# A change to a kernel

A Trainium2 kernel in Tile. Each change is traced through the code before it is run; then its result is given, and at the end why.

## The inputs

From the reference program:

~~~python
D_MODEL = 1024
BATCH = 1
SEQ = 512
DEPTH = 1
PLE_DIM = 256
ML_HEADS = 4
ML_DQK = 128
ML_DV = 256
ML_CONV = 4
ML_CHUNK = 64
SW_Q_HEADS = 16
SW_KV_HEADS = 4
SW_HEAD_DIM = 64
SW_WINDOW = 128
D_FF = 4 * D_MODEL
EPS = 1e-6
ML_QK_W = ML_HEADS * ML_DQK
ML_V_W = ML_HEADS * ML_DV
SW_Q_W = SW_Q_HEADS * SW_HEAD_DIM
SW_KV_W = SW_KV_HEADS * SW_HEAD_DIM
SPLIT_SIZES = (2 * ML_QK_W, ML_V_W, ML_V_W, 2 * ML_HEADS, SW_Q_W, SW_KV_W, SW_KV_W, D_MODEL, D_MODEL)
N_IN = sum(SPLIT_SIZES)
kernel_name = "hybrid_mlstm_swa_sink_parallel_block"
_drawn_inputs = setup_inputs
def setup_inputs(seed: int = 0) -> dict:
    key = jax.random.key(seed)
    ks = jax.random.split(key, 20)
    f32 = jnp.float32
    nrm = lambda k, shape, s: jax.random.normal(k, shape, f32) * s
    gain = lambda k, shape: 1.0 + 0.05 * jax.random.normal(k, shape, f32)
    b_if = jnp.concatenate([
        0.1 * jax.random.normal(ks[3], (DEPTH, ML_HEADS), f32),
        3.0 + 0.5 * jax.random.normal(ks[4], (DEPTH, ML_HEADS), f32),
    ], axis=-1)
    return {
        "x": jax.random.normal(ks[0], (BATCH, SEQ, D_MODEL), f32),
        "p": jax.random.normal(ks[1], (DEPTH, BATCH, SEQ, PLE_DIM), f32),
        "norm_mix_g": gain(ks[2], (DEPTH, D_MODEL)),
        "w_in": nrm(ks[5], (DEPTH, D_MODEL, N_IN), D_MODEL ** -0.5),
        "conv_qk": nrm(ks[6], (DEPTH, ML_CONV, 2 * ML_QK_W), ML_CONV ** -0.5),
        "b_if": b_if,
        "mlstm_norm_g": gain(ks[7], (DEPTH, ML_V_W)),
        "sinks": nrm(ks[8], (DEPTH, SW_Q_HEADS), 0.5),
        "w_branch_a": nrm(ks[9], (DEPTH, ML_V_W, D_MODEL), ML_V_W ** -0.5),
        "w_branch_b": nrm(ks[10], (DEPTH, SW_Q_W, D_MODEL), SW_Q_W ** -0.5),
        "w_out": nrm(ks[11], (DEPTH, D_MODEL, D_MODEL), D_MODEL ** -0.5),
        "norm_mlp_g": gain(ks[12], (DEPTH, D_MODEL)),
        "w_up": nrm(ks[13], (DEPTH, D_MODEL, D_FF), D_MODEL ** -0.5),
        "w_down": nrm(ks[14], (DEPTH, D_FF, D_MODEL), D_FF ** -0.5),
        "norm_ple_g": gain(ks[15], (DEPTH, D_MODEL)),
        "w_ple_gate": nrm(ks[16], (DEPTH, D_MODEL, D_MODEL), D_MODEL ** -0.5),
        "w_ple_proj": nrm(ks[17], (DEPTH, PLE_DIM, D_MODEL), PLE_DIM ** -0.5),
        "final_norm_g": gain(ks[18], (D_MODEL,)),
    }
def setup_inputs(seed=0):
    import zlib
    import numpy as np
    out = dict(_drawn_inputs(seed))
    spreads = {}
    factors = {'mlstm_norm_g': 3.946, 'sinks': 24.968, 'norm_ple_g': 26.211}
    for name, (base, spread) in spreads.items():
        noise = np.random.default_rng([zlib.crc32(name.encode()), seed]).standard_normal(out[name].shape)
        drawn = base * np.exp(spread * noise) if base else spread * noise
        out[name] = __import__('jax').numpy.asarray(drawn.astype(out[name].dtype))
    for name, factor in factors.items():
        out[name] = (out[name] * factor).astype(out[name].dtype)
    return out
~~~

## The kernel

This version passes the check below. Parts that the changes do not touch are left out, as marked.

~~~python
from contextlib import ExitStack
import numpy as np
import concourse.bass as bass
import concourse.tile as tile
from concourse import mybir
from concourse._compat import with_exitstack
from concourse.masks import make_identity
F32 = mybir.dt.float32
F32R = mybir.dt.float32r
AF = mybir.ActivationFunctionType
ALU = mybir.AluOpType
AX = mybir.AxisListType
P = 128
S = 512
D = 1024
NT = S // P
KT = D // P
EPS = 1e-6
# ... lines 19 to 21 left out
DFF = 4096
PLE = 256
NACT = 34
WB = 4
WRB = 4
LOOK = 2
LMB = 4
class Plan:
    def __init__(self, tc):
        self.tc, self.tasks, self.at, self.end = tc, [], {}, {}
    def add(self, engine, cost, emit, after=(), late=0.15):
        self.tasks.append((engine, cost, emit, list(after), late))
        return len(self.tasks) - 1
    def last(self, engine):
        return [i for i, t in enumerate(self.tasks) if t[0] == engine][-1:]
    def run(self):
        n = len(self.tasks)
        then = [[] for _ in range(n)]
        for i, t in enumerate(self.tasks):
            for d in t[3]:
                then[d].append(i)
        due, at = [0.0] * n, 0.0
        for i, t in enumerate(self.tasks):
            due[i] = at if t[0] == "PE" else 1e9
# ... lines 46 to 53 stand in the diff
            del ready[i]
            for ins in emit():
                self.tc.keep_in_program_order(ins)
                self.end[engine] = ins.ins
            if engine != "none":
                open_[engine] = begin + cost
# ... lines 60 to 66 stand in the diff
def block_kernel(
    ctx: ExitStack,
    tc: tile.TileContext,
    x: bass.AP,
    p: bass.AP,
    w_qkml: bass.AP,
    w_vml: bass.AP,
    w_o: bass.AP,
    w_vsif: bass.AP,
    w_qsw: bass.AP,
    w_ksw: bass.AP,
    w_ga: bass.AP,
    w_gb: bass.AP,
    w_a: bass.AP,
    w_b: bass.AP,
    w_out: bass.AP,
    w_up: bass.AP,
    w_upb: bass.AP,
    w_down: bass.AP,
    w_pg: bass.AP,
    w_pp: bass.AP,
    g_mix: bass.AP,
    g_ml: bass.AP,
    g_mlp: bass.AP,
# ... lines 91 to 96 left out
):
    nc = tc.nc
    V, A, G, T = nc.vector, nc.scalar, nc.gpsimd, nc.tensor
    def pool(stack, name, **kw):
        return stack.enter_context(tc.tile_pool(name=name, bufs=1, reuse_waits="tile", **kw))
# ... lines 102 to 107 left out
    tp_ = pool(ctx, "tk", side="right")
    c1 = pool(st_s, "c1", side="right")
    sp = pool(st_s, "sp", side="right")
    pp = pool(st_p, "pp", space=PSUM)
    n_names = [0]
    def nm(s):
        n_names[0] += 1
        return f"{s}_{n_names[0]}"
    def ps_g():
        return pp.tile([P, 512], F32, tag="g", bufs=2, name=nm("psg"))
    def ps_t():
        return pp.tile([P, 512], F32, tag="t", bufs=2, name=nm("pst"))
    def ps_a():
        return pp.tile([P, 1024], F32, tag="a", bufs=2, name=nm("psa"))
# ... lines 122 to 130 left out
    def big_hl(n):
        hl = [bp.tile([P, KT, 512], F32R, tag="big", bufs=2, name=nm(n)) for _ in range(2)]
# ... lines 133 to 137 left out
    def small(n, w, bufs=4):
        return cp.tile([P, w], F32, tag=f"{n}{w}", bufs=bufs, name=nm(n))
    def r32(t):
        return t.bitcast(F32)
    last_low = [None]
    def split(dst, src, scale=None):
        if scale is None:
            A.copy(dst[0], src)
            last_low[0] = V.tensor_sub(dst[1], src, r32(dst[0]))
        else:
            done = A.activation(dst[0], src, AF.Copy, scale=scale)
            V.scalar_tensor_tensor(dst[1], src, scale, r32(dst[0]), ALU.mult, ALU.subtract)
            return done
    def split_by_transfer(dst, src):
        A.copy(dst[0], src)
        A.activation(dst[1], src, AF.Copy, scale=-1.0)
        return nc.gpsimd.dma_start(out=r32(dst[1]), in_=src, accum_op=ALU.add)
    def load_raw(src, n):
        raw = wp.tile([P, 1024], F32, tag="wr", bufs=WRB, name=nm("wr"))
        nc.sync.dma_start(out=raw[:, :n], in_=src)
        return raw
    def load_w(src, n, dims, raw=None, cast=False):
        if raw is None:
            raw = load_raw(src, n)
# ... lines 162 to 168 left out
    def pairs(a, b):
        return [(a[0], b[0]), (a[0], b[1]), (a[1], b[0])]
    last_mm = [None]
    def chain(ps, ops, first, last, parts=False):
        for i, (l, r) in enumerate(ops):
            last_mm[0] = T.matmul(ps, l, r, start=first and i == 0, stop=last and i == len(ops) - 1, skip_group_check=parts)
    def quads(src, tags):
        t = []
        for i in range(len(tags)):
            if tags[i] == "wr":
                raw = wp.tile([P, 1024], F32, tag="wr", bufs=WRB, name=nm("wr"))
            else:
                raw = sp.tile([P, 1024], F32, tag=tags[i], bufs=LMB if tags[i] == "lm" else 2, name=nm("wq"))
# ... lines 182 to 184 left out
    def mm_T(ps, w, acts, first=True, last=True):
        ops = []
        for k in range(len(acts)):
            ops += pairs([q[:, k, :] for q in w], acts[k])
        chain(ps, ops, first, last)
    def mm_tok(ps, w, acts, m, first=True, last=True):
        ops = []
# ... lines 192 to 211 left out
    def cols(src, n, name, pool=cp):
# ... lines 213 to 224 left out
        for t, src in zip(early[k], (p, w_pp[0])):
# ... lines 226 to 249 left out
    def stir(n, bank=0):
# ... lines 251 to 268 left out
    def early_part(k):
        parts = []
        for i, t in enumerate(early[k]):
            hl = act_hl("eh")
# ... lines 273 to 283 left out
    e1, _ = early_part(1)
# ... lines 285 to 297 left out
    def norm(m):
        xn = tok_scratch("xn")
        ss = small("ss", 1)
        A.activation(xn, xt[m], AF.Square, accum_out=ss)
        rs = rstd_of(ss, D)
        for c in range(2):
            o = slice(c * 512, (c + 1) * 512)
            done = V.scalar_tensor_tensor(xn[:, o], xt[m][:, o], rs, gmix[:, o], ALU.mult, ALU.mult)
        return xn, done.ins
    turned = [None]
    def columns(m, xn):
# ... lines 309 to 316 left out
        for k in range(0, KT, n):
            dst = [t[:, k : k + n, m * P : (m + 1) * P] for t in h2]
            src = (ps if m % 2 else halves[k // 4]).rearrange("p (k c) -> p k c", k=n)
# ... lines 320 to 328 left out
        hl = [wp.tile([P, 1024], F32R, tag=t, bufs=WB, name=nm(t))[:, : n * 264] for t in ("wh", "wl")]
# ... lines 330 to 350 left out
        xn2, _ = norm(2)
# ... lines 352 to 361 left out
        ps = ps_g()
# ... lines 363 to 368 left out
    def proj_T(wd, i, bank=ps_g):
        ps = bank()
# ... lines 371 to 376 left out
        hi, lo = [r32(t[:, :, :P]) for t in h2]
# ... lines 378 to 383 left out
    A11, A12, A22 = h_part(1, 1), h_part(1, 2), h_part(2, 2)
# ... lines 385 to 393 left out
        for kh in range(2):
# ... lines 395 to 398 left out
    s1, s1h = h_sum("s1", hf_part(2, 1), hf_part(2, 2), ALU.add)
    s2, s2h = h_sum("s2", s1h, hf_part(1, 1), ALU.subtract)
    S2 = h_split(s2)
    S1 = h_split(s1)
# ... lines 403 to 408 left out
        ps = ps_t()
        mm_T(ps, load_w(w_ksw[i], KT * P, KT) if i else wk0, hT)
        both = [act_r("kk"), act_r("kk")]
# ... lines 412 to 422 left out
        ps = proj_T(w_qsw, i)
# ... lines 424 to 430 left out
    S3, S4 = [], []
    def late_sums():
        s4, _ = h_sum("s4", hf_part(1, 2), s2h, ALU.subtract)
        s3, _ = h_sum("s3", hf_part(1, 1), hf_part(2, 1), ALU.subtract)
# ... lines 435 to 437 left out
    def seven(form, prod, X, Y, Z, b, post, own_first=False, sums_late=False):
        b11, b12, b21, b22 = b
# ... lines 440 to 455 left out
        own = last_mm[0].ins
# ... lines 457 to 490 left out
        X, Y, Z = [b[:, :512], b[:, 512:]], [ps_t(), ps_t()], [ps_g(), ps_g()]
        def prod(ps, f, w, kh, first, last=False):
            for t in range(2):
                ops = []
                for k in range(2):
                    ops += pairs([h[:, t * P : (t + 1) * P] for h in f[2 * kh + k]], [h[:, k, :] for h in w])
                chain(ps[t], ops, first and kh == 0, last and kh == 1, True)
        seven(lambda r: load_w(None, 1024, 2, r), prod, X, Y, Z, [raws[2 * i : 2 * i + 2] for i in range(4)], post, own_first, sums_late)
    def post_by_tokens(done):
        keep = {}
# ... lines 501 to 518 left out
        two = lambda t: t.rearrange("p (h d) -> p h d", h=2)
# ... lines 520 to 535 left out
    def row(n):
        return c1.tile([P, 512], F32, tag="row", bufs=NH, name=nm(n))
# ... lines 538 to 556 left out
        A.activation(lf, lf, AF.Exp, scale=-1.0)
        A.activation(lf, lf, AF.Ln, bias=1.0)
# ... lines 559 to 575 left out
        A.activation(em, mst, AF.Exp, scale=-1.0)
# ... lines 577 to 593 left out
    def gate_proj(wd, beside={}):
# ... lines 595 to 601 left out
            def prod(ps, f, w, _, first, last=False):
                for t in range(2):
                    ops = []
                    for k in range(4):
                        ops += pairs([h[:, k, t * P : (t + 1) * P] for h in w], f[k])
                    chain(ps[:, t, :] if ps is X else ps[t], ops, first, last, True)
            def both(op, o, ps, *k):
                if ps is X:
                    op(o, ps, *k)
                else:
                    for t in range(2):
                        op(o[:, t, :], ps[t], *[a[:, t, :] for a in k])
# ... lines 614 to 645 left out
        ps = proj_T(w_qkml, i)
        acc = act_f("acc")
        A.activation(acc, ps, AF.Copy, scale=cw[:, i * 4 + 3 : i * 4 + 4])
# ... lines 649 to 661 left out
        k0 = max(n - 1, 0) * P
# ... lines 663 to 680 left out
        V.tensor_reduce(mx, lm3, AX.X, ALU.max, negate=True)
# ... lines 682 to 715 left out
        sums = {n: swa_sum(kp, terms[n]) for n in reversed(ns)}
# ... lines 717 to 763 left out
    def ml_decay(h):
# ... lines 765 to 774 left out
        for s in range(NT):
            for t in range(s, NT):
                src = dg if t == s else pr
# ... lines 778 to 784 left out
    def ml_scores(h):
        two, one = ps_a(), ps_t()
        psc = [two[:, :512], two[:, 512:896], one[:, :256], one[:, 256:]]
        q, k = qk[h], qk[4 + h]
        for s in range(NT):
            n0 = min(s, 2) * P
            ops = pairs([t[:, s * P : (s + 1) * P] for t in k], [t[:, n0:] for t in q])
# ... lines 792 to 794 left out
        hl = []
# ... lines 796 to 801 left out
    def ml_out(h):
# ... lines 803 to 805 left out
        for half in (1, 0):
            pn = ps_a().rearrange("p (n c) -> p n c", n=2)
            for t in (2 * half, 2 * half + 1):
                for s in range(t + 1):
                    hi, lo = [q[:, (t - s) * P : (t - s + 1) * P] for q in wT[s]]
# ... lines 811 to 835 left out
    t2 = [None] * 8
    def branch_b(i):
        ps = ps_g()
        mm_T(ps, load_w(w_b[i], KT * P, KT, cast=True), yb)
        t2[i] = act_f("gb")
        V.tensor_mul(t2[i], ps, gate_of(gbd, i))
    def ya_of(h):
        both = ps_a() if h % 2 else None
# ... lines 844 to 860 left out
        for _ in range(1 if h else 2):
# ... lines 862 to 881 left out
    def merge(i):
        ps = ps_t() if i == KT - 1 else ps_g()
# ... lines 884 to 887 left out
        if i % 2 == 0:
            t = act_r("mg")
            own = [t[:, :256], t[:, 256:]]
            split(own, sg[:, 256:])
            F11.append(own)
        else:
            own = act_hl("mg")
# ... lines 895 to 898 left out
    def merge_sums(even, odd):
# ... lines 900 to 906 left out
        def parts(two, src):
            hl = act_hl("ms")
# ... lines 909 to 913 left out
    xk = [tk("xk")[:, :D] for _ in range(NT)]
# ... lines 915 to 919 left out
                t = wp.tile([P, 1024], F32, tag="wr", bufs=WRB, name=nm("wr"))
# ... lines 921 to 943 left out
    def ps_g():
        return pp.tile([P, 512], F32, tag="g", bufs=2, name=nm("psg"))
    def columns_of(dst, k, g):
        ps = pair()[:, 0, :]
# ... lines 948 to 950 left out
    def two_columns_of(dst, k, g):
        ps = pair()
        for c in range(2):
            for m in range(NT):
                T.transpose(ps[:, c, m * P : (m + 1) * P], xk[m][:, (k + c) * P : (k + c + 1) * P], ident)
        return [split(dst[k + c], ps[:, c, :], g[:, k + c : k + c + 1]) for c in range(2)][1]
    def up_w(f):
        return load_w(w_up[f], KT * P, KT)
    x1b = [t.rearrange("p k c -> p (k c)") for t in big_hl("x1")[0]]
    X1 = [[t[:, j * 1792 : (j + 1) * 1792] for t in x1b] for j in range(2)]
    def x1_of(k):
        return [t[:, k % 2 * 512 : (k % 2 + 1) * 512] for t in X1[k // 2]]
    def out_proj():
        b11, b12, b21, b22 = b_out
        X = [ps_g(), ps_g()]
        Y, Z = [[t[:, 0, :], t[:, 1, :]] for t in (pair(), pair())]
        def form(raw):
            return load_w(None, 1024, 2, raw)
        def half(ps, f, w, kh, first, last):
            for t in range(2):
                ops = []
                for k in range(2):
                    ops += pairs([h[:, t * P : (t + 1) * P] for h in f[2 * kh + k]], [h[:, k, :] for h in w])
                chain(ps[t], ops, first and kh == 0, last and kh == 1, True)
        def prod(ps, f, b, first, last):
            for kh in range(2):
                half(ps, f, form(b[kh]), kh, first, last)
        def part_of(r, c, t):
            return xk[t + (2 if r == 1 else 0)][:, (c - 1) * 512 : c * 512]
        def acc(ps, r, c):
            for t in range(2):
                o = part_of(r, c, t)
                V.tensor_add(o, ps[t], o)
        prod(X, F11, b11, True, False)
        q1 = [act_f("q1") for _ in range(2)]
        for t in range(2):
            copied = A.copy(q1[t], X[t])
        with tc.issue_after(copied.ins):
            later()
        for r, c in ((2, 1), (2, 2), (1, 2)):
            for t in range(2):
                nc.gpsimd.dma_start(out=part_of(r, c, t), in_=q1[t], accum_op=ALU.add)
        for kh in range(2):
            V.tensor_add(b11[kh], b12[kh], b11[kh])
        prod(X, F12, b21, False, True)
        acc(X, 1, 1)
        with tc.issue_after(last_mm[0].ins):
            prod(Z, G2, b11, True, False)
        acc(Z, 2, 1)
        prod(Y, G3, b12, True, False)
        acc(Y, 2, 2)
        for kh in range(2):
            V.tensor_sub(b21[kh], b21[kh], b11[kh])
            V.tensor_sub(b11[kh], b22[kh], b11[kh])
        prod(Z, G1, b11, False, False)
        acc(Z, 2, 2)
        prod(Y, F22, b21, False, True)
        acc(Y, 2, 1)
        half(Z, G4, form(b22[0]), 0, False, False)
        two_columns_of([x1_of(k) for k in range(4)], 0, gmlp)
# ... lines 1011 to 1027 stand in the diff
    st_m, st_n = ExitStack(), ExitStack()
    np_ = pool(st_n, "np")
# ... lines 1030 to 1071 stand in the diff
    def load_raw_to(t, src):
        nc.sync.dma_start(out=t, in_=src)
        return t
    def wr():
        return wp.tile([P, 1024], F32, tag="wr", bufs=WRB, name=nm("wr"))
    def new_uf():
# ... lines 1078 to 1125 stand in the diff
        parts = []
        def high():
            parts.extend(wp.tile([P, 1024], F32R, tag=t, bufs=WB, name=nm(t)) for t in ("wh", "wl"))
            return [A.copy(parts[0], slots[user])]
        def low():
            return [V.tensor_sub(parts[1], slots[user], r32(parts[0]))]
        free = [forms[-WB]["use"]] if len(forms) >= WB else []
        h = plan.add("ACT", HI, high, deps + free + [w["hi"] for w in forms[-1:]])
        lo = plan.add("DVE", LO, low, [h] + free)
# ... lines 1135 to 1146 stand in the diff
    def sca(cost, op, deps):
        return plan.add("ACT", cost, lambda: [op()], deps)
    done_with = {}
# ... lines 1150 to 1155 stand in the diff
        tag = "wr" if i % 2 == 0 else "wd"
        name = [(i, n) for n in ("b11", "b21", "b12", "b22")]
        l11, l21, l12, l22 = [load(tag, w_upb[4 * i - 8 + n], u) for u, n in zip(name, (0, 2, 1, 3))]
        b11, b21, b12, b22 = name
        keep = {}
        def half(ps):
            return ps[:, :, :256]
        def two(t):
            return t.rearrange("p (a b) -> p a b", a=2)
        def fs():
            return keep["fs"]
        def begin():
            keep["fs"], hl = F(), new_uf()
            uf_of[i] = hl
        def prod(ps, b, user, deps, first, last, more=([], [])):
            w = form(user, 4, deps)
            def side(t):
                def emit(got):
                    ops = []
                    for j in range(4):
                        ops += pairs([h[:, j, t * P : (t + 1) * P] for h in got], x1_block(j, b))
# ... lines 1177 to 1193 stand in the diff
            else:
                read = dep = [vec(0.61, lambda: V.tensor_add(two(keep[k]), half(ps), two(keep[k])), dep)]
                dep = [sca(0.55, lambda: A.activation(keep[k], keep[k], AF.Relu), dep)]
            made = sca(0.55, lambda: A.activation(flat(fs()[:, slot : slot + 1]), keep[k], AF.Square), dep + done_with.get("F", []))
            done_with[k] = [made]
            return read, made
        def part(b, dep):
            o = {A11: 1, A22: 2, A12: 3}[b]
            return split_tasks(
                lambda: [t[:, b * 512 : (b + 1) * 512] for t in uf_of[i]], lambda: flat(fs()[:, o : o + 1]), 512, [dep]
# ... lines 1204 to 1211 stand in the diff
        t4 = vec(LO, lambda: V.tensor_sub(slots[b21], slots[b21], slots[b11]), [t2, w2["lo"]])
        t1 = vec(LO, lambda: V.tensor_sub(slots[b11], slots[b22], slots[b11]), [t4, w6["lo"]])
        read, c11 = result(1, Y, [w2["use"], k1, begun_set], "k1")
        done_with[id(Y)] = read
        a11 = part(A11, c11)
        w5 = prod(Z, S1, b11, [t1], True, False, (done_with.get(id(Z), []), []))
        k2 = kept("k2", X, w6["use"], done_with.get("k2", []))
        w7 = prod(X, S3, b12, [t3], False, False, ([k2], []))
        k5 = kept("k5", Z, w5["use"], done_with.get("k5", []))
        w3 = prod(Z, S4, b22, [l22], False, True, ([k5], []))
        read, c22 = result(2, X, [w7["use"], k5], "k5")
        a22 = part(A22, c22)
        w4 = prod(X, A22, b21, [t4], False, True, (read, []))
        read, c12 = result(3, Z, [w3["use"], k2], "k2")
        done_with[id(Z)] = read
# ... lines 1227 to 1237 stand in the diff
            slots["last", l] = [w["lo"]]
        slots["last", l22].append(t1)
        ready[i] = {A11: a11, A12: a12, A22: a22, S1: last, S2: last, S3: last, S4: last}
    G1_ = []
    uf_of = {}
    def down(q, ready):
        names = ("b11", "b21", "b12", "b22")
        src = {
            (n, kh): ("wr" if i < 2 else "wd", w_down[q * 8 + 4 * kh + (0, 2, 1, 3)[i]], (q, n, kh, "d"))
            for i, n in enumerate(names)
            for kh in range(2)
        }
        ld = {k: load(*v) for k, v in src.items()}
        raw = lambda n, kh: slots[q, n, kh, "d"]
        X, Y, Z = role
        Gb = G1_
        if q == 3:
            Y = Gb
        def prod(ps, a, user, kh, deps, first, last, more=([], [])):
            w = form((q, user, kh, "d"), 2, deps)
            def side(t):
                def emit(got):
                    ops = []
                    for k in range(2):
                        o = a * 512 + k * 256 + t * P
# ... lines 1263 to 1269 stand in the diff
        def acc(ps, toks, n, deps):
            def one(t):
# ... lines 1272 to 1311 stand in the diff
    def ple_rows():
        ep = scratch[0]
        t = load_raw(p, 1024)
# ... lines 1315 to 1326 stand in the diff
        down(q, ready)
    plan.run()
    for engine in ("SP", "ACT"):
        ctx.enter_context(tc.issue_after(plan.end[engine]))
    st_m.close()
    scratch = [pool(st_n, "ep")]
    pT = ple_rows()
    wp1 = load_w(w_pp[1], 2 * 512, 2)
    st_n.close()
    tp = pool(ctx, "tp")
    pe = [tp.tile([P, D], F32, name=nm("pe")) for _ in range(NT)]
    gfin = tp.tile([P, D], F32, name="gfin")
    nc.sync.dma_start(out=gfin, in_=g_fin.broadcast_to([P, D]))
    glast = tp.tile([P, D], F32, name="glast")
    for m in range(NT):
        nc.gpsimd.dma_start(out=pe[m][:, :512], in_=ped[:, m, :])
    def ple(m):
        ps = ps_g()
        mm_tok(ps, wp1, pT, m)
        return A.copy(pe[m][:, 512:], ps)
    x2b, x2 = big_hl("x2")
    turned_2 = []
    for k in range(0, KT, 2):
        evicted = two_columns_of(x2, k, gple)
        turned_2.append(evicted.ins)
# ... lines 1352 to 1355 left out
    fs = cp.tile([P, NT, 4], F32, name="fs")
    with tc.issue_after(evicted.ins):
        for m in range(NT):
            junk = tp.tile([P, D], F32, tag="junk", bufs=1, name=nm("junk"))
            ss = small("ss", 1)
            A.activation(junk, xk[m], AF.Square, accum_out=ss)
            rk.append(rstd_of(ss, D))
    def tmp(n):
        return tp.tile([P, 512], F32, tag="tmp", bufs=8, name=nm(n))
    def gate(m, c, n, ps, s=None):
        sg = tmp("sgp")
        A.activation(sg[:, :n], ps, AF.Sigmoid, scale=rk[m])
        if m == NT - 1 and s is not None:
            tc.keep_in_program_order(nc.scalar.preload_act_table_set("sqrt_and_others"))
        pr = tmp("prod")[:, :n]
        V.tensor_mul(pr, sg[:, :n], pe[m][:, c : c + n])
        part = xk[m][:, c : c + n]
        V.tensor_add(part, part, pr)
        if s is None:
            A.activation(sg[:, :n], part, AF.Square, accum_out=fs[:, m, c // 256 : c // 256 + 1])
            return None
        ss = one("fss")
        V.tensor_tensor_reduce(sg[:, :n], part, part, 1.0, s, ALU.mult, ALU.add, ss)
        return ss
    def one(n):
        return tp.tile([P, 1], F32, tag=n, bufs=4, name=nm(n))
    def inv_sqrt(ss):
        bits, y, t = one("bits"), one("iy"), one("it")
        I = mybir.dt.int32
        V.tensor_scalar(bits.bitcast(I), ss.bitcast(I), 1, None, ALU.logical_shift_right)
        V.tensor_scalar(y.bitcast(I), bits.bitcast(I), -1.0, float(0x5F3759DF), ALU.mult, ALU.add)
        for three in (3.0, 12.0, 768.0):
            V.tensor_scalar(t, y, y, ss, ALU.mult, ALU.mult)
            V.tensor_scalar(y, t, three, y, ALU.subtract, ALU.mult)
        return y
    def final(m, ss):
        if m < NT - 1:
            rs = inv_sqrt(ss)
        else:
            rs = one("frs")
            sd = one("fsd")
            A.activation(sd, ss, AF.Sqrt, scale=2.0**-26)
            V.reciprocal(rs, sd)
        A.activation(zs[m], zs[m], AF.Copy, scale=rs)
        (nc.sync if m < NT - 1 else nc.scalar).dma_start(out=out[m * P : (m + 1) * P, :512], in_=zs[m])
        o = xk[m][:, 512:]
        V.scalar_tensor_tensor(o, o, rs, g_of(m)[:, 512:], ALU.mult, ALU.mult)
# ... lines 1403 to 1405 left out
    for c in range(4):
        with tc.issue_after(turned_2[c]) if c else ExitStack():
            w = load_w(w_pg[c], 2 * 512, 2)
        if c == 2:
            with tc.issue_after(last_low[0].ins):
                V.tensor_scalar_mul(glast, gfin, D**0.5 / 8192)
                V.tensor_scalar_mul(gfin, gfin, -(D**0.5) / 8192)
        for m in range(NT):
            mm_tok(pv[m], w, x2[2 * c : 2 * c + 2], m, first=c == 0, last=c == 3)
# ... lines 1415 to 1417 left out
    for m in range(NT):
        gate(m, 0, 512, pv[m])
        zs.append(tp.tile([P, 512], F32, name=nm("z")))
        V.tensor_mul(zs[m], xk[m][:, :512], g_of(m)[:, :512])
    wg = [load_w(w_pg[4 + c], 2 * 512, 2) for c in range(4)]
    for m in range(NT):
        for o, n in ((0, 512),) if m == 0 else ((0, 256), (256, 256)):
            ps = ps_g()[:, :n]
            for c in range(4):
                mm_tok(ps, [q[:, :, o : o + n] for q in wg[c]], x2[2 * c : 2 * c + 2], m, first=c == 0, last=c == 3)
            if m and o == 0:
                gate(m, 512, n, ps)
            if o == 0:
                s = one("fse")
                V.tensor_scalar(s, fs[:, m, :1], fs[:, m, 2:3] if m else 0.0, D * EPS, ALU.add, ALU.add)
            if m == 0 or o:
                final(m, gate(m, 512 + o, n, ps, s))
_ORDER = [
    "x", "p", "w_qkml", "w_vml", "w_o", "w_vsif", "w_qsw", "w_ksw", "w_ga", "w_gb", "w_a", "w_b", "w_out",
    "w_up", "w_upb", "w_down", "w_pg", "w_pp", "g_mix", "g_ml", "g_mlp", "g_ple", "g_fin", "conv", "b_if", "sinks",
]
def _t_form(w, kt=KT):
    k, n = w.shape
    c = k // (kt * P)
    return w.reshape(c, kt, P, n // P, P).transpose(3, 0, 2, 1, 4).reshape(n // P * c, P, kt * P)
def _tok_form(w, kt, width):
    k, n = w.shape
    c = k // (kt * P)
    return w.reshape(c, kt, P, n // width, width).transpose(3, 0, 2, 1, 4).reshape(n // width * c, P, kt * width)
# ... lines 1447 to 1453 stand in the diff
    return _quarters(w).reshape(2, 4, P, 1024).transpose(1, 0, 2, 3).reshape(8, P, 1024)
def _heads(w):
    k = w.shape[0]
    return w.reshape(k, 2, 2, 4, 64).transpose(0, 1, 3, 2, 4).reshape(k, 1024)
def _columns(g):
    return g.reshape(-1, P).T
def _layout(i):
    w = i["w_in"][0]
    down = i["w_down"][0]
    return {
        "x": i["x"][0],
        "p": i["p"][0, 0].T.reshape(2, P, S).transpose(1, 0, 2).reshape(P, 2 * S),
        "w_qkml": _t_form(w[:, 0:1024]),
        "w_vml": _by_quarter(w[:, 1024:2048]),
        "w_o": _by_quarter(w[:, 2048:3072]),
        "w_vsif": _tok_form(np.concatenate([w[:, 4360:4616], w[:, 3072:3080]], axis=1), KT, 264)[0],
        "w_qsw": _t_form(_heads(w[:, 3080:4104])),
        "w_ksw": _t_form(w[:, 4104:4360]),
        "w_ga": _halves(w[:, 4616:5640]),
        "w_gb": _halves(w[:, 5640:6664]),
        "w_a": _t_form(i["w_branch_a"][0]),
        "w_b": _t_form(_heads(i["w_branch_b"][0].T).T),
        "w_out": _by_quarter(i["w_out"][0]),
        "w_up": _t_form(i["w_up"][0][:, :1024]),
        "w_upb": _by_set(i["w_up"][0][:, 1024:]),
        "w_down": np.concatenate([_quarters(down[q * 1024 : (q + 1) * 1024]) for q in range(4)], axis=0),
# ... lines 1480 to 1486 left out
        "conv": i["conv_qk"][0].reshape(4, KT, P).transpose(2, 1, 0).reshape(P, KT * 4),
# ... lines 1488 to 1490 left out
def kernel(**inputs):
# ... lines 1492 to 1497 left out
    for name in _ORDER:
        a = np.ascontiguousarray(laid[name])
        arrays[f"in_{name}"] = a
        args.append(nc.dram_tensor(f"in_{name}", a.shape, mybir.dt.from_np(a.dtype), kind="ExternalInput").ap())
    args.append(nc.dram_tensor("out_0", (S, D), F32, kind="ExternalOutput").ap())
# ... lines 1503 to 1505 left out
    return r.results[0]["out_0"].reshape(1, S, D)
~~~

## The check

Each version is built for the chip and then run in the instruction-level simulator with its race detector on. The run must end, and the outputs must be finite and agree with the reference within bounds. A version can fail by a data race, a semaphore race, a deadlock, NaN or inf, wrong values, a read of memory that it has not written, or a refusal by the build. The simulator fills memory that was never written with NaN and refuses most reads of bytes that still belong to an earlier tile. Tile gives a tile its slot at its first write; tiles of one tag take their slots in the order in which the code first writes them, while other ready work may be reordered; a deadlock over slots is found when the kernel is built.

## Change 1, to the kernel above

~~~diff
--- before.py
+++ after.py
@@ -46,8 +46,9 @@
             at += t[1] if t[0] == "PE" else 0
         for i in reversed(range(n)):
             t = self.tasks[i]
-            due[i] = min([due[i]] + [due[j] - t[1] - t[4] for j in then[i]])
-        open_, wait, ready = {}, [len(t[3]) for t in self.tasks], {i: 0.0 for i, t in enumerate(self.tasks) if not t[3]}
+            if t[0] != "PE":
+                due[i] = min([due[i]] + [due[j] - t[1] - t[4] for j in then[i]])
+        open_, wait, ready = {"SP": -20.0, "POOL": -20.0}, [len(t[3]) for t in self.tasks], {i: -20.0 if t[0] == "SP" else 0.0 for i, t in enumerate(self.tasks) if not t[3]}
         while ready:
             begin, _, i = min((max(ready[i], open_.get(self.tasks[i][0], 0.0)), due[i], i) for i in ready)
             engine, cost, emit, _, late = self.tasks[i]
@@ -60,7 +61,7 @@
             for j in then[i]:
                 wait[j] -= 1
                 end = begin + cost + (late if self.tasks[j][0] != engine else 0)
-                self.at[j] = max(self.at.get(j, 0.0), end)
+                self.at[j] = max(self.at.get(j, -20.0), end)
                 if not wait[j]:
                     ready[j] = self.at[j]
 @with_exitstack
@@ -1011,17 +1012,15 @@
         two_columns_of([x1_of(k) for k in range(4)], 2, gmlp)
         half(Z, G4, form(b22[1]), 1, False, True)
         acc(Z, 1, 2)
+    def up_part(ps, w, k):
+        chain(ps, sum((pairs([q[:, c, :] for q in w], x1[c]) for c in range(k, k + 4)), []), k == 0, k == 4, True)
     def begin_up():
         ps, w = [ps_g(), ps_g()], [up_w(0), up_w(1)]
-        def part(f, k):
-            mm_T(ps[f], [q[:, k : k + 4, :] for q in w[f]], x1[k : k + 4], k == 0, k == 4)
-        part(0, 0)
+        up_part(ps[0], w[0], 0)
         two_columns_of(x1, 4, gmlp)
         two_columns_of(x1, 6, gmlp)
-        part(1, 0)
-        part(0, 4)
-        part(1, 4)
-        return ps
+        up_part(ps[1], w[1], 0)
+        return ps, w
     out_proj()
     st_s.close()
     st_a.close()
@@ -1030,42 +1029,13 @@
     mp = pool(st_m, "mp")
     X1 += [[np_.tile([P, 1792], F32R, tag="x1", bufs=4, name=nm("x1")) for _ in range(2)] for _ in range(2)]
     x1 = [x1_of(k) for k in range(KT)]
-    begun = begin_up()
+    begun, begun_w = begin_up()
     def F():
         return mp.tile([P, 4, 2, 256], F32, tag="F", bufs=1, name=nm("F"))
-    kts = [0]
-    def kt(n):
-        kts[0] += 1
-        return np_.tile([P, 512], F32, tag=("k0", "k1", "k2", "k5")[kts[0] % 4], bufs=1, name=nm(n))
     def wd():
         return np_.tile([P, 1024], F32, tag="wd", bufs=4, name=nm("wd"))
     A11, A22, A12, S3, S2, S1, S4 = range(7)
     r2 = cp.tile([P, NT], F32, name="r2")
-    def squares():
-        for m in range(NT):
-            junk = wd()
-            ss = small("ss", 1)
-            A.activation(junk, xk[m], AF.Square, accum_out=ss)
-            V.tensor_scalar(ss, ss, 1.0 / D, EPS, ALU.mult, ALU.add)
-            V.reciprocal(r2[:, m : m + 1], ss)
-    def sums(s21, s11, s22, s12, s4=None):
-        V.tensor_add(s22, s21, s22)
-        V.tensor_sub(s21, s11, s21)
-        V.tensor_sub(s11, s22, s11)
-        V.tensor_sub(s12 if s4 is None else s4, s12, s11)
-    x1_s4 = []
-    def x1_sums():
-        s4 = wd()
-        for j in range(4):
-            t = wd()
-            hi, lo = [r32(q[:, :1024]) for q in X1[j]]
-            V.tensor_add(t, hi, lo)
-            x1_s4.append(s4[:, j * 256 : (j + 1) * 256])
-            sums(*[t[:, i * 256 : (i + 1) * 256] for i in range(4)], x1_s4[j])
-            split([q[:, 1024:] for q in X1[j]], t[:, :768])
-    def x1_last_sum():
-        for j in range(4):
-            split([q[:, :256] for q in X1[j]], x1_s4[j])
     def x1_block(j, b):
         o = {S4: 0, A11: 1, A22: 2, A12: 3, S3: 4, S2: 5, S1: 6}[b] * 256
         return [q[:, o : o + 256] for q in X1[j]]
@@ -1078,48 +1048,21 @@
         return [np_.tile([P, 7 * 512], F32R, tag="uf", bufs=4, name=nm("uf")) for _ in range(2)]
     def flat(t):
         return t.rearrange("p a b c -> p (a b c)")
-    def own_parts(hl, fs, b, n=1):
-        o = {A11: 1, A22: 2, A12: 3}[b]
-        split([t[:, b * 512 : (b + n) * 512] for t in hl], flat(fs[:, o : o + n]))
-    def sum_parts(hl, fs):
-        sums(*[flat(fs[:, i : i + 1]) for i in range(4)])
-        split([t[:, 3 * 512 :] for t in hl], flat(fs))
-    def up_first(uf):
-        for f in range(8):
-            if f < 2:
-                ps = begun[f]
-            else:
-                ps = ps_g()
-                mm_T(ps, up_w(f), x1)
-            a = kt("rt")
-            A.activation(a, ps, AF.Relu)
-            if f % 4 == 0:
-                fs, hl = F(), new_uf()
-                uf.append(hl)
-            two = lambda t: t.rearrange("p (a b) -> p a b", a=2)
-            done = A.activation(fs[:, 2 * (f % 2) : 2 * (f % 2) + 2, f % 4 // 2, :], two(a), AF.Square)
-            if f == 2:
-                with tc.issue_after(done.ins):
-                    squares()
-                    x1_sums()
-            if f % 4 == 2:
-                own_parts(hl, fs, A11)
-            if f % 4 == 3:
-                own_parts(hl, fs, A22, 2)
-                sum_parts(hl, fs)
-        x1_last_sum()
     role = [pair() for _ in range(3)]
     plan = Plan(tc)
     LO, HI, HALF_UP, HALF_DOWN = 1.15, 0.98, 1.45, 1.37
     forms, ring, slots = [], {"wr": [], "wd": []}, {}
+    def ring_free(tag):
+        old = ring[tag]
+        return old[-1:] + (slots["last", old[-4]] if len(old) > 3 else [])
+    def add_to(t, src, user):
+        return plan.add("POOL", 1.2, lambda: [nc.gpsimd.dma_start(out=slots[user], in_=src, accum_op=ALU.add)], [t], 5.0)
     def load(tag, src, user):
         def go():
             slots[user] = (wr if tag == "wr" else wd)()
             return [nc.sync.dma_start(out=slots[user], in_=src)]
-        old = ring[tag]
-        after = old[-1:] + (slots["last", old[-4]] if len(old) > 3 else [])
-        t = plan.add("SP", 1.3, go, after, 2.5)
-        old.append(t)
+        t = plan.add("SP", 1.3, go, ring_free(tag), 2.5)
+        ring[tag].append(t)
         slots["last", t] = []
         return t
     def form(user, dims, deps):
@@ -1135,12 +1078,12 @@
         w = {"hi": h, "lo": lo, "get": lambda: [q.rearrange("p (k c) -> p k c", k=dims) for q in parts]}
         forms.append(w)
         return w
+    def products(ops_of):
+        for ps, ops, first, last in ops_of:
+            for j, (l, r) in enumerate(ops):
+                yield T.matmul(ps, l, r, start=first and j == 0, stop=last and j == len(ops) - 1, skip_group_check=True)
     def on_pe(w, cost, emit, deps):
-        def go():
-            for ps, ops, first, last in emit(w["get"]()):
-                for j, (l, r) in enumerate(ops):
-                    yield T.matmul(ps, l, r, start=first and j == 0, stop=last and j == len(ops) - 1, skip_group_check=True)
-        w["use"] = plan.add("PE", cost, go, [w["lo"]] + deps + plan.last("PE"))
+        w["use"] = plan.add("PE", cost, lambda: products(emit(w["get"]())), [w["lo"]] + deps + plan.last("PE"))
         return w["use"]
     def vec(cost, op, deps):
         return plan.add("DVE", cost, lambda: [op()], deps)
@@ -1150,6 +1093,113 @@
     def split_tasks(dst, src, n, deps):
         h = sca(n / 512 * 0.48 + 0.05, lambda: A.copy(dst()[0], src()), deps)
         return vec(n / 512 * 0.54 + 0.06, lambda: V.tensor_sub(dst()[1], src(), r32(dst()[0])), [h])
+    def k_tile(k):
+        return np_.tile([P, 512], F32, tag=k, bufs=1, name=nm(k))
+    def held(tag, release=()):
+        ring[tag].append(plan.add("none", 0, lambda: [], ring_free(tag)))
+        slots["last", ring[tag][-1]] = list(release)
+        return ring[tag][-1]
+    def feature_sums(fs, c21, a11, a22, a12):
+        row = lambda o: flat(fs()[:, o : o + 1])
+        s1 = vec(0.61, lambda: V.tensor_sub(row(2), row(2), row(0)), [c21, a22])
+        s3 = vec(0.61, lambda: V.tensor_sub(row(0), row(0), row(1)), [s1])
+        s2 = vec(0.61, lambda: V.tensor_add(row(1), row(2), row(1)), [s3, a11])
+        return vec(0.61, lambda: V.tensor_sub(row(3), row(3), row(1)), [s2, a12])
+    def x1_tasks():
+        made = []
+        s4 = {}
+        for j in range(4):
+            t = {}
+            got = held("wd")
+            def add(j=j, t=t):
+                t[0] = wd()
+                hi, lo = [r32(q[:, :1024]) for q in X1[j]]
+                return V.tensor_add(t[0], hi, lo)
+            at = lambda i, t=t: t[0][:, i * 256 : (i + 1) * 256]
+            v = vec(LO, add, [got])
+            v = vec(0.335, lambda at=at: V.tensor_sub(at(2), at(2), at(0)), [v])
+            v = vec(0.335, lambda at=at: V.tensor_sub(at(0), at(0), at(1)), [v])
+            v = vec(0.335, lambda at=at: V.tensor_add(at(1), at(2), at(1)), [v])
+            free = vec(0.335, lambda at=at, j=j: V.tensor_sub(s4_of(j), at(3), at(1)), [v])
+            v = split_tasks(lambda j=j: [q[:, 1024:] for q in X1[j]], lambda t=t: t[0][:, :768], 768, [v])
+            slots["last", got] = [v, free]
+            made.append((v, free))
+        got = held("wd")
+        junk, ss = {}, [{} for _ in range(NT)]
+        v = got
+        for m in range(NT):
+            def square(m=m):
+                if not m:
+                    junk[0] = wd()
+                ss[m][0] = small("ss", 1)
+                return A.activation(junk[0], xk[m], AF.Square, accum_out=ss[m][0])
+            v = sca(1.05, square, [v])
+            u = vec(0.2, lambda m=m: V.tensor_scalar(ss[m][0], ss[m][0], 1.0 / D, EPS, ALU.mult, ALU.add), [v])
+            done_with["r2", m] = [vec(0.2, lambda m=m: V.reciprocal(r2[:, m : m + 1], ss[m][0]), [u])]
+        slots["last", got] = [v]
+        return made
+    x1_k = {}
+    def s4_of(j):
+        k = ("k2", "k5")[j // 2]
+        if k not in x1_k:
+            x1_k[k] = k_tile(k)
+        return x1_k[k][:, j % 2 * 256 : (j % 2 + 1) * 256]
+    def up_first(sums):
+        use, free, bank, tiles = [], [], {}, {}
+        for f in range(8):
+            i = f // 4
+            fs = lambda i=i: tiles[i]
+            if f % 4 == 0:
+                def begin(i=i):
+                    tiles[i] = F()
+                    uf_of[i] = new_uf()
+                    return []
+                begun_set = plan.add("none", 0, begin, done_with.get("F", []))
+            bank[f] = begun[f] if f < 2 else None
+            if f < 2:
+                ops = [(begun[f], sum((pairs([q[:, k, :] for q in begun_w[f]], x1[k]) for k in range(4, 8)), []), False, True)]
+                use.append(plan.add("PE", 2.72, lambda ops=ops: products(ops), plan.last("PE")))
+                forms.append({"hi": begun_set, "use": use[-1]})
+            else:
+                def emit(got, f=f):
+                    bank[f] = ps_g()
+                    return [(bank[f], sum((pairs([q[:, k, :] for q in got], x1[k]) for k in range(KT)), []), True, True)]
+                user = ("f", f)
+                l = load("wr", w_up[f], user)
+                w = form(user, KT, [l])
+                slots["last", l] = [w["lo"]]
+                use.append(on_pe(w, 5.45, emit, free[f - 2]))
+            keep = {}
+            k = ("k0", "k1")[f % 2]
+            def relu(f=f, k=k, keep=keep):
+                keep[0] = k_tile(k)
+                return A.activation(keep[0], bank[f], AF.Relu)
+            def square(f=f, keep=keep, fs=fs):
+                two = keep[0].rearrange("p (a b) -> p a b", a=2)
+                return A.activation(fs()[:, 2 * (f % 2) : 2 * (f % 2) + 2, f % 4 // 2, :], two, AF.Square)
+            v = sca(0.55, relu, [use[-1]] + done_with.get(k, []))
+            free.append([v])
+            v = sca(0.55, square, [v, begun_set])
+            done_with[k] = [v]
+            part = lambda o, n, i=i, fs=fs: split_tasks(
+                lambda: [t[:, o * 512 : (o + n) * 512] for t in uf_of[i]], lambda: flat(fs()[:, o : o + n]), n * 512, [v]
+            )
+            if f % 4 == 2:
+                a11 = part(1, 1)
+            if f % 4 == 3:
+                a22 = part(2, 2)
+                v = feature_sums(fs, v, a11, a22, a22)
+                last = split_tasks(lambda i=i: [t[:, 3 * 512 :] for t in uf_of[i]], lambda fs=fs: flat(fs()), 2048, [v])
+                done_with["F"] = [last]
+                ready[i] = {A11: a11, A12: a22, A22: a22, S1: last, S2: last, S3: last, S4: last}
+        done_with[id(G1_)] = free[7]
+        x1_ready[A11] = x1_ready[A12] = x1_ready[A22] = []
+        x1_ready[S1] = x1_ready[S2] = x1_ready[S3] = [m for m, _ in sums]
+        x1_ready[S4] = [
+            split_tasks(lambda j=j: [q[:, :256] for q in X1[j]], lambda j=j: s4_of(j), 256, [use[-1], sums[j][1]])
+            for j in range(4)
+        ]
+        done_with["k2"], done_with["k5"] = x1_ready[S4][:2], x1_ready[S4][2:]
     def up_set(i, ready):
         X, Y, Z = role
         role[:] = [Y, Z, X]
@@ -1177,17 +1227,17 @@
                     return [(half(ps)[:, t, :], ops, first, last)]
                 return emit
             for t in range(2):
-                on_pe(w, HALF_UP, side(t), more[t])
+                on_pe(w, HALF_UP, side(t), more[t] + x1_ready[b])
             return w
         def kept(k, ps, dep, free):
             def op():
-                keep[k] = np_.tile([P, 512], F32, tag=k, bufs=1, name=nm(k))
+                keep[k] = k_tile(k)
                 return A.copy(two(keep[k]), half(ps))
             return sca(0.53, op, [dep] + free)
         def result(slot, ps, dep, k=None):
             if k is None:
                 def relu():
-                    keep["k0"] = np_.tile([P, 512], F32, tag="k0", bufs=1, name=nm("k0"))
+                    keep["k0"] = k_tile("k0")
                     return A.activation(two(keep["k0"]), half(ps), AF.Relu)
                 k, dep = "k0", [sca(0.53, relu, dep + done_with.get("k0", []))]
                 read = dep
@@ -1204,8 +1254,8 @@
             )
         begun_set = plan.add("none", 0, lambda: begin() or [], done_with.get("F", []) + done_with.get(("uf", i), []))
         w1 = prod(X, A11, b11, [l11], True, False, (done_with.get(id(X), []), []))
-        t3 = vec(LO, lambda: V.tensor_sub(slots[b12], slots[b22], slots[b12]), [l12, l22])
-        t2 = vec(LO, lambda: V.tensor_add(slots[b11], slots[b12], slots[b11]), [t3, w1["lo"]])
+        t3 = add_to(l12, w_upb[4 * i - 8 + 3], b12)
+        t2 = vec(LO, lambda: V.tensor_sub(slots[b11], slots[b12], slots[b11]), [t3, w1["lo"]])
         w2 = prod(Y, A12, b21, [l21], True, True, (done_with.get(id(Y), []), []))
         k1 = kept("k1", X, w1["use"], done_with.get("k1", []))
         w6 = prod(X, S2, b11, [t2], False, False, ([k1], []))
@@ -1227,11 +1277,7 @@
         a12 = part(A12, c12)
         read, c21 = result(0, X, [w4["use"]])
         done_with[id(X)] = read
-        row = lambda o: flat(fs()[:, o : o + 1])
-        s1 = vec(0.61, lambda: V.tensor_add(row(2), row(0), row(2)), [c21, a22])
-        s3 = vec(0.61, lambda: V.tensor_sub(row(0), row(1), row(0)), [s1])
-        s2 = vec(0.61, lambda: V.tensor_sub(row(1), row(2), row(1)), [s3, a11])
-        s4 = vec(0.61, lambda: V.tensor_sub(row(3), row(3), row(1)), [s2, a12])
+        s4 = feature_sums(fs, c21, a11, a22, a12)
         last = split_tasks(lambda: [t[:, 3 * 512 :] for t in uf_of[i]], lambda: flat(fs()), 2048, [s4])
         done_with["F"] = [last]
         for l, w in ((l11, w5), (l21, w4), (l12, w7), (l22, w3)):
@@ -1263,7 +1309,7 @@
                         ops += pairs([h[:, o : o + P] for h in uf_of[2 * q + kh]], [h[:, k, :] for h in got])
                     return [(ps[t] if ps is Gb else ps[:, t, :], ops, first and kh == 0, last and kh == 1)]
                 return emit
-            own = [ready[2 * q + kh][a]] if ready else []
+            own = [ready[2 * q + kh][a]]
             return w, [on_pe(w, HALF_DOWN, side(t), more[t] + own) for t in range(2)]
         def target(toks, n, t):
             return xk[2 * toks + t][:, n * 512 : (n + 1) * 512], r2[:, 2 * toks + t : 2 * toks + t + 1]
@@ -1272,40 +1318,46 @@
                 def op():
                     o, f = target(toks, n, t)
                     return V.scalar_tensor_tensor(o, ps[t] if ps is Gb else ps[:, t, :], f, o, ALU.mult, ALU.add)
-                return vec(0.66, op, [deps[t]])
+                return vec(0.66, op, [deps[t]] + done_with["r2", 2 * toks + t])
             a = [one(t) for t in range(2)]
             done_with[id(ps)] = a
             return [[t] for t in a]
+        def half(ps, a, user, kh, dep, first, last, more=None):
+            m = more or [done_with.get(id(ps), [])] * 2
+            return prod(ps, a, user, kh, [dep], first, last, m if kh == 0 else ([], []))
         def both(ps, a, user, deps, first, last, more=None):
-            ws, us = [], None
-            for kh in range(2):
-                m = more or [done_with.get(id(ps), [])] * 2
-                w, us = prod(ps, a, user, kh, deps[kh], first, last, m if kh == 0 else ([], []))
-                ws.append(w)
-            return ws, us
+            (w0, _), (w1, u) = [half(ps, a, user, kh, deps[kh], first, last, more) for kh in range(2)]
+            return [w0, w1], u
         n2 = range(2)
         sub = lambda o, a, b: lambda: V.tensor_sub(raw(*o), raw(*a), raw(*b))
-        w1, u1 = both(Gb, A11, "b11", [[ld["b11", kh]] for kh in n2], q == 0, False)
-        more = acc(Gb, 1, 0, u1) if q == 3 else None
-        t3 = [vec(LO, sub(("b12", kh), ("b22", kh), ("b12", kh)), [ld["b12", kh], ld["b22", kh]]) for kh in n2]
-        add = lambda kh: lambda: V.tensor_add(raw("b11", kh), raw("b12", kh), raw("b11", kh))
-        t2 = [vec(LO, add(kh), [t3[kh], w1[kh]["lo"]]) for kh in n2]
-        w2, u2 = both(X, A12, "b21", [[ld["b21", kh]] for kh in n2], True, True)
+        w1, w2, w6, w5, t1, t2, t3, t4 = [[None] * 2 for _ in range(8)]
+        more = None
+        for kh in range(2):
+            if not q:
+                w2[kh], u2 = half(X, A12, "b21", kh, ld["b21", kh], True, True)
+            w1[kh], u1 = half(Gb, A11, "b11", kh, ld["b11", kh], q == 0, False)
+            t3[kh] = add_to(ld["b12", kh], w_down[q * 8 + 4 * kh + 3], (q, "b12", kh, "d"))
+            t2[kh] = vec(LO, sub(("b11", kh), ("b12", kh), ("b11", kh)), [t3[kh], w1[kh]["lo"]])
+            if q == 3 and kh == 1:
+                more = acc(Gb, 1, 0, u1)
+            if q:
+                w2[kh], u2 = half(X, A12, "b21", kh, ld["b21", kh], True, True)
         acc(X, 1, 0, u2)
-        w6, u6 = both(Y, S2, "b11", [[t2[kh]] for kh in n2], q < 3, False, more)
-        t4 = [vec(LO, sub(("b21", kh), ("b21", kh), ("b11", kh)), [t2[kh], w2[kh]["lo"]]) for kh in n2]
-        t1 = [vec(LO, sub(("b11", kh), ("b22", kh), ("b11", kh)), [t4[kh], w6[kh]["lo"]]) for kh in n2]
+        for kh in range(2):
+            w6[kh], u6 = half(Y, S2, "b11", kh, t2[kh], q < 3, False, more)
+            t4[kh] = vec(LO, sub(("b21", kh), ("b21", kh), ("b11", kh)), [t2[kh], w2[kh]["lo"]])
+            t1[kh] = vec(LO, sub(("b11", kh), ("b22", kh), ("b11", kh)), [t4[kh], w6[kh]["lo"]])
+            w5[kh], u5 = half(Z, S1, "b11", kh, t1[kh], True, False)
         y1 = acc(Y, 1, 1, u6)
-        w7, u7 = both(Y, S3, "b12", [[t3[kh]] for kh in n2], False, False, y1)
+        z1 = acc(Z, 0, 1, u5)
+        w7, u7 = both(Y, S3, "b12", t3, False, False, y1)
         y2 = acc(Y, 0, 1, u7)
-        w5, u5 = both(Z, S1, "b11", [[t1[kh]] for kh in n2], True, False)
-        z1 = acc(Z, 0, 1, u5)
-        w4, u4 = both(Y, A22, "b21", [[t4[kh]] for kh in n2], False, True, y2)
+        w3, u3 = both(Z, S4, "b22", [ld["b22", kh] for kh in n2], False, True, z1)
+        acc(Z, 1, 1, u3)
+        w4, u4 = both(Y, A22, "b21", t4, False, True, y2)
         acc(Y, 0, 0, u4)
-        w3, u3 = both(Z, S4, "b22", [[ld["b22", kh]] for kh in n2], False, True, z1)
-        acc(Z, 1, 1, u3)
         for kh in n2:
-            done_with["uf", 2 * q + 2 + kh] = [w3[kh]["use"]]
+            done_with["uf", 2 * q + 2 + kh] = [w4[kh]["use"]]
         for n, w in (("b11", w5), ("b21", w4), ("b12", w7), ("b22", w3)):
             for kh in n2:
                 slots["last", ld[n, kh]] = [w[kh]["lo"]] + ([t1[kh]] if n == "b22" else [])
@@ -1315,12 +1367,11 @@
         pT = [ep.tile([P, 1024], F32R, name=nm("pT")) for _ in range(2)]
         split(pT, t)
         return [[q[:, k * 512 : (k + 1) * 512] for q in pT] for k in range(2)]
-    first = []
-    up_first(first)
-    uf_of.update(enumerate(first))
-    G1_.extend([ps_g(), ps_g()])
-    down(0, None)
-    ready = {}
+    ready, x1_ready = {}, {}
+    up_first(x1_tasks())
+    banks = plan.add("none", 0, lambda: G1_.extend([ps_g(), ps_g()]) or [], done_with[id(G1_)])
+    done_with[id(G1_)] = [banks]
+    down(0, ready)
     for q in range(1, 4):
         up_set(2 * q, ready)
         up_set(2 * q + 1, ready)
@@ -1447,7 +1498,7 @@
 def _halves(w):
     return w.reshape(4, 2, P, 2, 2, 256).transpose(4, 1, 3, 2, 0, 5).reshape(8, P, 1024)
 def _by_set(w):
-    return w.reshape(4, 2, P, 3, 2, 2, 2, P).transpose(3, 4, 1, 6, 2, 0, 5, 7).reshape(24, P, 1024)
+    return w.reshape(4, 2, P, 6, 2, 2, P).transpose(3, 1, 5, 2, 0, 4, 6).reshape(24, P, 1024)
 def _quarters(w):
     return w.reshape(2, 2, 2, P, 2, 512).transpose(0, 2, 4, 3, 1, 5).reshape(8, P, 1024)
 def _by_quarter(w):
~~~

### Trace

1. Inventory in the diff's order.
   - `Plan.run`: PE tasks are no longer pulled earlier by successors; SP and POOL start at -20.
   - `begin_up`: half of f=0 and half of f=1 only; the weights `w` are returned with the two "g" banks.
   - Removed: `kt`, `squares`, `sums`, `x1_sums`, `x1_last_sum`, `own_parts`, `sum_parts`, the old `up_first`.
   - New: `ring_free`, `add_to` (POOL accumulating DMA into a weight slot), `products`, `k_tile`, `held`, `feature_sums`, `x1_tasks`, `s4_of`, a planned `up_first`.
   - `up_set`: b12 becomes b12+b22 by DMA, t2 is subtracted the other way round, `x1_ready` is awaited.
   - `down`: new order of halves, "r2" dependencies, `done_with["uf", ...]` from w4.
   - `_by_set`: a shorter reshape.

2. `_by_set`. The old column index splits as 3·2·2·2·128 with the order (3,4,1,6,2,0,5,7). The new one merges 3·2 into 6 with the order (3,1,5,2,0,4,6). Both give set, row half, 128-column half, partition, k, 256-column half, column. 4·2·128·6·2·2·128 is 1024·3072, so the array is unchanged.

3. Do the new signs still give the product? With row0=A21, row1=A11, row2=A22, row3=A12: `V.tensor_sub(row(2), row(2), row(0))` makes S1=A22-A21; S3=A21-A11; S2=A22-A21+A11; S4=A12-S2. The weights are t3=b12+b22 by `add_to`; `V.tensor_sub(slots[b11], slots[b12], slots[b11])` makes t2=b12+b22-b11; t4=b21-t2=b21+b11-b12-b22; t1=b22-t2=b11-b12. This is the earlier scheme with the inner index 2 negated and the four sums and their partners negated in pairs. Check C22 = A11·b11+S2·t2+S3·t3+S1·t1. The A11 terms are b11+(b12+b22-b11)-(b12+b22)=0. The A21 terms are -(b12+b22-b11)+(b12+b22)-(b11-b12)=b12. The A22 terms are (b12+b22-b11)+(b11-b12)=b22. That is A21·b12+A22·b22, which is right. `x1_tasks` makes the same sums with at(0..3). The signs close.

4. `add_to`. It depends on the load `l12`, and adds the same DRAM block that b22 is loaded from, `w_upb[4 * i - 8 + 3]` or `w_down[q * 8 + 4 * kh + 3]`. It is fp32 to fp32, issued from GpSimd. The Trainium skill page on DMA says that accumulate belongs to SWDGE and that such a DMA must wait for the earlier DMA's semaphore. The accumulate reads and writes a tile that the load wrote, so Tile puts that wait in; t2 and the b12 form follow t3. Closed.

5. "wd" and "wr" rings. Five `held("wd")` tasks come first. The fifth waits for `slots["last"]` of the first, which lists the split and the S4 subtraction. A later load may be emitted before `square` first writes its tile, but every tile that must give up a slot has its readers already emitted, so no cycle is seen. Closed.

6. "g" banks and weight forms in `up_first`. f=0 and f=1 finish the started groups with start=False and 12 products each; f=2 to 7 take `ps_g()` after `free[f - 2]`, the Relu of the bank two earlier. The `forms` entries for f=0,1 carry "use", so `forms[-WB]["use"]` exists. `G1_` takes its banks after `free[7]`. Closed.

7. `uf` columns in `up_first`. What does the reader expect? `A11, A22, A12, S3, S2, S1, S4 = range(7)`, so A11 is 0, A22 is 1, A12 is 2. In `down`, `o = a * 512 + k * 256 + t * P` and `h[:, o : o + P] for h in uf_of[2 * q + kh]`. A11 therefore reads columns 0 to 511, A22 reads 512 to 1023 and A12 reads 1024 to 1535.

8. Who writes them for sets 0 and 1? The removed `own_parts` kept two numbers apart: destination `b * 512`, source row `o = {A11: 1, A22: 2, A12: 3}[b]`. The new lambda has one: `lambda: [t[:, o * 512 : (o + n) * 512] for t in uf_of[i]], lambda: flat(fs()[:, o : o + n])`.
   - f=2: `part(1, 1)` writes columns 512 to 1023 from row 1, which is A11 in A22's place.
   - f=3: `part(2, 2)` writes columns 1024 to 2047 from rows 2 and 3, which is A22 in A12's place and A12 in S3's.
   - `last`: `t[:, 3 * 512 :]` writes columns 1536 to 3583, four rows, which are S3, S2, S1, S4 as expected.
   - f=6 and f=7 repeat this for i=1.
   Columns 0 to 511 of both the high and the low tile of sets 0 and 1 get no write.

9. Does anything else fill 0 to 511? `begin` only calls `new_uf()` and returns []. The `part` in `up_set` uses `b * 512` correctly, but only for i from 2 to 7, into tiles made by its own `new_uf()`. The tag "uf" has 4 buffers, so sets 0 and 1 take all four with fresh tiles; no earlier "uf" tile filled them. Nothing closes the gap.

10. First reader. `down(0, ready)`, kh=0: `half(X, A12, "b21", ...)` reads 1024 to 1535, written but holding A22. Next `half(Gb, A11, "b11", 0, ...)` takes q=kh=0, a=0: its matmuls use `uf_of[0]` columns 0 to 127 and 128 to 255 for t=0,1 at k=0, then 256 to 511 at k=1. These bytes were never written under that tile. Its dependency `ready[0][A11]` is `a11`, the task that wrote the other columns, so the order is kept but the bytes are not there.

11. Remaining places. `feature_sums` waits for a11 before overwriting row 1 and for a22 before rows 2 and 3. `x1_ready[S4]` waits for `use[-1]`, the last reader of x1, before columns 0 to 255 of X1 are replaced. In `down`, `acc` now waits for `done_with["r2", m]`, made in `x1_tasks`. `done_with["uf", ...]` takes w4, the last product in PE order. All close.

12. Forecast. The build has no visible cause to refuse. The missing write of columns 0 to 511 is certain on every schedule, and the first A11 product of `down(0)` should meet it: a read of unwritten bytes, or bytes of an earlier tile. The misplaced A22 and A12 parts would give wrong values, but would show only at the end.

Verdict before the run: it reads memory that it has not written, or goes out of bounds (chance of passing: 3 in 100).

### Result

The version read memory that it had not written, or went out of bounds.

~~~text
RuntimeError: Attempt to read data for sbuf tensor uf_883_4989 (id: 751) accessed memory that's potentially conflicting with
  - mg_792_4479 (line 129, id: 674)
~~~

## Trying a fix

Steps 7 to 10 found it. uf_883_4989 (id 751) is the "uf" tile being read; mg_792_4479 (line 129, id 674) is the earlier tile whose bytes remain in the unwritten columns. `part` must separate destination block from source row, and each block here is the row minus one.

~~~diff
--- before.py
+++ after.py
@@ -1183,5 +1183,5 @@
             done_with[k] = [v]
             part = lambda o, n, i=i, fs=fs: split_tasks(
-                lambda: [t[:, o * 512 : (o + n) * 512] for t in uf_of[i]], lambda: flat(fs()[:, o : o + n]), n * 512, [v]
+                lambda: [t[:, (o - 1) * 512 : (o - 1 + n) * 512] for t in uf_of[i]], lambda: flat(fs()[:, o : o + n]), n * 512, [v]
             )
             if f % 4 == 2:
~~~

`part(1, 1)` now writes columns 0 to 511 and `part(2, 2)` 512 to 1535; `last` writes 1536 to 3583, so all seven blocks are filled once, each from its own row. No task, tile or dependency is added. The remaining risk is a fault first reached after this read, such as a race on the accumulating transfers or a wrong value; the signs and the order of users check out. Chance of passing: 86 in 100.

The patched version passed the check.

The pass confirms that the shifted destination closes the refused read and leaves the output within bounds; the patched version was not run on a chip. It is a cure: columns 0 to 511 now get A11, and A22 and A12 return to their own blocks. It adds no task or order and gives up no part of the change. The one lambda serves both sets 0 and 1, so no second place needs mending.

## Why change 1 failed

The rule that decides the case is the check's own: most reads of bytes that still belong to an earlier tile are refused, this matmul's among them, and a new tile brings no contents with it. A dependency on `a11` orders the reader after a write, but cannot supply columns that the write missed. Before the change `own_parts` protected these lines, since it took the destination from `b * 512` and the row from the separate table `o`.

By the code, a chip would multiply whatever bytes were left in those columns and the misplaced blocks, giving wrong results (not run).

The trace in hindsight. Steps 7 to 10 decided it. The message adds what the trace left open, the earlier owner, an `mg` tile. Step 1 is false in "t2 is subtracted the other way round": before the change t2 was `V.tensor_add(slots[b11], slots[b12], slots[b11])`, and the change made it a subtraction. Step 9 is inexact in "only calls `new_uf()`": `begin` also calls `F()`, which fills no `uf` column. The wrong values that step 12 expected from the misplaced A22 and A12 parts never came to show: the read stopped the failing version first, and the line that the patch changes places all three blocks. The pass also supports, in the simulator, the closings on signs, rings and `add_to`.

To carry over. When a copy helper is rewritten so that one index serves both a source row and a destination column, compare the written column ranges with those the consumer's block constants address, including the first block.
